# A change to a kernel

A Trainium2 kernel in raw Bass. Each change is traced through the code before it is run; then its result is given, and at the end why.

## The inputs

From the reference program:

~~~python
D_MODEL = 2048
BATCH = 1
SEQ = 512
DEPTH = 1
N_MIXERS = 4
N_SWA = (DEPTH + 3) // N_MIXERS
N_RWKV = (DEPTH + 2) // N_MIXERS
N_MLSTM = (DEPTH + 1) // N_MIXERS
N_FOX = DEPTH // N_MIXERS
SWA_HEAD_DIM = 64
SWA_HEADS = D_MODEL // SWA_HEAD_DIM
SWA_KV_HEADS = SWA_HEADS // 8
SWA_GROUP = SWA_HEADS // SWA_KV_HEADS
SWA_WIDTH = SWA_HEADS * SWA_HEAD_DIM
SWA_KV_WIDTH = SWA_KV_HEADS * SWA_HEAD_DIM
SWA_IN = 2 * SWA_WIDTH + 2 * SWA_KV_WIDTH
SWA_WINDOW = 128
SWA_BLOCK = 128
REL_BUCKETS = 32
REL_MAX_DIST = 128
RWKV_HEAD_DIM = 64
RWKV_HEADS = D_MODEL // RWKV_HEAD_DIM
RWKV_DECAY_LORA = 96
RWKV_AAA_LORA = 96
RWKV_N_MIX = 6
MLSTM_HEADS = 8
MLSTM_V_DIM = D_MODEL // MLSTM_HEADS
MLSTM_QK_DIM = MLSTM_V_DIM // 2
MLSTM_QK_WIDTH = MLSTM_HEADS * MLSTM_QK_DIM
MLSTM_V_WIDTH = MLSTM_HEADS * MLSTM_V_DIM
MLSTM_IN = 2 * MLSTM_QK_WIDTH + 3 * MLSTM_V_WIDTH + 2 * MLSTM_HEADS
MLSTM_CHUNK = 128
FOX_HEAD_DIM = 64
FOX_HEADS = D_MODEL // FOX_HEAD_DIM
FOX_BLOCK = 128
def setup_inputs(seed=0):
    out = dict(first_inputs(seed))
    for name, value in second_inputs(seed + 1).items():
        if name != "x":
            out[name + "_2"] = value
    return out
def setup_inputs(seed=0):
    import zlib
    import numpy as np
    out = dict(_drawn_inputs(seed))
    spreads = {}
    factors = {'swa_norm': 4.499,
     'swa_q_gain': 8.0,
     'swa_k_gain': 8.0,
     'swa_sinks': 8.0,
     'norm_w_2': 3.905,
     'q_norm_w_2': 8.0,
     'k_norm_w_2': 7.46,
     'lambda_q1_2': 4.056,
     'lambda_k1_2': 2.952,
     'subln_w_2': 8.0}
    for name, (base, spread) in spreads.items():
        noise = np.random.default_rng([zlib.crc32(name.encode()), seed]).standard_normal(out[name].shape)
        drawn = base * np.exp(spread * noise) if base else spread * noise
        out[name] = __import__('jax').numpy.asarray(drawn.astype(out[name].dtype))
    for name, factor in factors.items():
        out[name] = (out[name] * factor).astype(out[name].dtype)
    return out
~~~

## The kernel

This version passes the check below. Parts that the changes do not touch are left out, as marked.

~~~python
import math
from contextlib import ExitStack
import numpy as np
import concourse.bass as bass
from concourse import mybir
P = 128
TOK = 512
META = 16
ALL = META + TOK
D = 2048
KC = D // P
NB = TOK // P
QTR = KC // 4
POINTS = 8
HEADS, KV, HD = 32, 4, 64
# ... lines 16 to 18 left out
UNITS = 4
BUCKETS, MAX_DIST = 32, 128
REL_COLS = 3 * P - 1
# ... lines 22 to 46 left out
    before = (k < m).astype(f)
# ... lines 48 to 69 left out
def build(nc, x, rel_bias, norm1, w_in1, q_gain1, k_gain1, sinks, w_out1, meta, norm2, w_in2, q_gain2, k_gain2,
          lq1, lk1, lq2, lk2, subln, w_out2, c_mats, c_rope, c_causal, c_strict, c_rel, rel_rows, x1, out):
    with ExitStack() as ctx:
        def sb(name, shape, dt=F32, scope=ctx):
            return scope.enter_context(nc.sbuf_tensor(name, shape, dt))
        def sem(name):
            return ctx.enter_context(nc.semaphore(name))
# ... lines 77 to 81 left out
        mixed = sb("mixed", [P, KC, TOK])
        rows = mixed[:, :, :].rearrange("p (t a) n -> p t (a n)", t=NB)
        mats = sb("mats", [P, 4, P])
        ident, head_ones, ones, before = (mats[:, i, :] for i in range(4))
# ... lines 86 to 90 left out
        eps = sb("eps", [P, 2])
        chain_raw = sb("chain_raw", [P, ALL])
        shared = ExitStack()
        qd = sb("qd", [P, 2, TOK], F32R, scope=shared)
        shared.close()
        chain_sq = sb("chain_sq", [P, ALL])
        chain_rs = sb("chain_rs", [P, ALL])
        gate_e = sb("gate_e", [P, TOK])
        shared = ExitStack()
        gate_raw = sb("gate_raw", [P, TOK], scope=shared)
        y_col = sb("y_col", [P, TOK], scope=shared)
        shared.close()
        shared = ExitStack()
        kd_h = sb("kd_h", [P, 2, TOK], F32R, scope=shared)
        shared.close()
        lk_l = sb("lk_l", [P, TOK], F32R)
        later_h = sb("later_h", [P, TOK], F32R)
        one = ExitStack()
        rel = ExitStack()
        relw = sb("relw", [BUCKETS, HEADS], scope=rel)
# ... lines 111 to 130 stand in the diff
        two = ctx
        rope = sb("rope", [P, 2, ALL], scope=two)
        causal = sb("causal", [P, ALL], scope=two)
        rs2 = sb("rs2", [P, ALL], scope=two)
# ... lines 135 to 150 left out
        shared = ExitStack()
        pT2 = sb("pT2", [P, TOK], scope=shared)
        strict = pT2[:, 0:3 * P].rearrange("p (n m) -> p n m", n=3)
        shared.close()
        lk_h = sb("lk_h", [P, TOK], F32R, scope=two)
        shared = ExitStack()
        kd_l = sb("kd_l", [P, 2, TOK], F32R, scope=shared)
        shared.close()
# ... lines 159 to 169 left out
        G = ps("G", [P, 4, TOK])
        S = ps("S", [P, 2, TOK])
        T = ps("T", [P, TOK])
        O = ps("O", [P, TOK])
        raw_in = [sem(f"raw_in{i}") for i in range(2)]
        raw_late = [sem(f"raw_late{i}") for i in range(2)]
        sbq_in = sem("sbq_in")
        mats_in, c_in, c2_in, m_in, x_in = sem("mats_in"), sem("c_in"), sem("c2_in"), sem("m_in"), [sem(f"x_in{t}") for t in range(NB)]
        sets_ok = sem("sets_ok")
        w_hi, w_lo, tile_done = sem("w_hi"), sem("w_lo"), sem("tile_done")
        sq_act, sq_dve, rs_done, diag_ok, rs1_mm, rs1_ok = (
            sem(n) for n in ("sq_act", "sq_dve", "rs_done", "diag_ok", "rs1_mm", "rs1_ok"))
        gain_in, gain_t, gain_ok = sem("gain_in"), sem("gain_t"), sem("gain_ok")
        t_done, x_hi, x_lo = sem("t_done"), sem("x_hi"), sem("x_lo")
        meta_rows, meta_t, meta_f, meta_hi, meta_lo = (
# ... lines 185 to 199 stand in the diff
        sq_col, sq_sum, chunk_free, n2_stat, n2_rs = (
            sem(n) for n in ("sq_col", "sq_sum", "chunk_free", "n2_stat", "n2_rs"))
        m_sq, m_ssq, m_rs = (sem(n) for n in ("m_sq", "m_ssq", "m_rs"))
        e_raw = sem("e_raw")
        y_in, y_raw, y_t, y_sum, y_out = ([sem("y_in0"), sem("y_in1")], sem("y_raw"), sem("y_t"), sem("y_sum"),
                                          [sem("y_out0"), sem("y_out1")])
        lam_mid, lam_ok = sem("lam_mid"), sem("lam_ok")
        used = {n: sem("used_" + n) for n, *_ in TILES2}
        n_evict = sem("n_evict")
        n_raw, n_stat, n_ln, n_rs, n_kn, n_rot, n_mid = (
            sem(n) for n in ("n_raw", "n_stat", "n_ln", "n_rs", "n_kn", "n_rot", "n_mid"))
        v_raw, v_t = sem("v_raw"), sem("v_t")
        e_gate = sem("e_gate")
        d_sm, d_smn, d_min, d_s, d_neg, d_exp, d_mid, d_w, d_t, d_pT, d_pv, d_tm, d_ptm, d_pvm = (
            sem("d_" + n) for n in ("sm", "smn", "min", "s", "neg", "exp", "mid", "w", "t", "pT", "pv", "tm",
                                    "ptm", "pvm"))
        d_sq, d_stat, d_ln, d_rs, d_norm, d_out = (sem("d_" + n) for n in ("sq", "stat", "ln", "rs", "norm", "out"))
        b_z, b_abs, b_e, b_ln, b_sp, b_lk, b_c, b_a, b_pv, b_zero, b_sum, b_kh, b_kl, b_lh, b_ll, b_out = (
            sem("b_" + n) for n in ("z", "abs", "e", "ln", "sp", "lk", "c", "a", "pv", "zero", "sum", "kh", "kl", "lh", "ll",
                                    "out"))
        exact_ok = sem("exact_ok")
        df_hi, df_lo = sem("df_hi"), sem("df_lo")
        def after(eng, s, value):
            if not isinstance(value, int) or value > 0:
                eng.wait_ge(s, value)
# ... lines 225 to 231 left out
        ds = bass.ds
# ... lines 233 to 248 left out
        SWA_T = {7: 0, 9: 1, 11: 2, 13: 3}
# ... lines 250 to 259 left out
        def _(sp):
            def weights(tile, slot, w_v, col):
                for part, s in enumerate((raw_in[slot], raw_late[slot])):
                    c = slice(part * KC // 2, part * KC // 2 + KC // 2)
                    after(sp, w_lo, 4 * (tile - 2) + 2 * part + 2)
                    sp.dma_start(raw[:, slot, c, :], w_v[:, c, ds(col, P)]).then_inc(s, 16)
# ... lines 266 to 339 left out
        def _(pool):
# ... lines 341 to 368 left out
            def sinks_of(i, g):
                u = 4 * i + g
                after(pool, a_es, 8 * (u - 1))
                pool.tensor_copy(sink_u[:, g % 2, :, :], sink[:, :, ds(8 * g + 2 * i, 2)]).then_inc(sinku_ok, 1)
# ... lines 373 to 380 left out
            pool.wait_ge(a_out, 8 * UNITS)
            pool.dma_start(metar[:, :], meta).then_inc(m_in, 16)
            pool.dma_start(strict, c_strict.rearrange("k p m -> p k m")).then_inc(m_in, 16)
            for n, v in enumerate((lq1, lk1, lq2, lk2)):
                pool.dma_start(lamv[:, n, :], v.rearrange("(a n) -> a n", a=1).broadcast_to([P, HD])).then_inc(m_in, 16)
            pool.dma_start(rope[:, :, :], c_rope.rearrange("k p m -> p k m")).then_inc(c2_in, 16)
            pool.dma_start(causal[:, :], c_causal).then_inc(c2_in, 16)
            def sb_query_weights(h):
                after(pool, w_lo, 4 * (T_HEAD + 8 * h + SBQ - 2) + 4)
                pool.dma_start(raw[:, 0, :, :], w2_v[:, :, ds(P * h, P)]).then_inc(sbq_in, 16)
# ... lines 391 to 394 left out
        def _(pe):
# ... lines 396 to 415 left out
            def x_bank(c):
                return S[:, c % 2, :] if c % 4 < 2 else G[:, c % 4, :]
# ... lines 418 to 431 left out
            pe.transpose(T[:, 0:2 * KC], gain_rows, ident[0:2 * KC, 0:2 * KC]).then_inc(gain_t, 1)
            for c in range(4):
                x_transpose_in(c)
            def first_factors():
                pe.wait_ge(diag_ok, NB)
                for t in range(NB):
                    mm = pe.matmul(O[:, P * t:P * t + P], ones, diag[:, t, :], start=True, stop=True)
                mm.then_inc(rs1_mm, 1)
                pe.wait_ge(c_in, 16 * 12)
# ... lines 441 to 447 stand in the diff
                if g == KV // 2:
                    pe.wait_ge(rel_ok, 1)
                else:
                    pe.wait_ge(kv_v, 2)
                for t in range(NB):
                    mm = pe.transpose(T[:, P * t:P * t + P], chain_raw[:, P * t:P * t + P], ident)
                mm.then_inc(kv_t, 1)
            for g in range(KV):
                def at_point(p, g=g):
                    if g == 1 and p == 3:
                        first_factors()
                    if 0 < g <= KV // 2 and p == 5:
                        key_stat(g - 1)
                    if g > KV // 2 and p == 5:
                        value_transpose(g - 1)
                if g == 1:
                    pe.wait_ge(x_lo, KC)
# ... lines 465 to 471 stand in the diff
                mm.then_inc(q_stat, 1)
            def swa_scores(u, g, j):
                a, width = (0, P) if j == 0 else (P * (j - 1), 2 * P)
                if j == 0:
                    after(pe, q_lo, 2 * u + 2)
                    pe.wait_ge(kv_lo, 2 * KV)
                after(pe, a_ev, 4 * u + j - 1)
                for hh in range(2):
                    q_block = qs[:, hh, P * j:P * j + P]
                    dst = S[:, j % 2, 2 * P * hh:2 * P * hh + width]
                    pe.matmul(dst, q_block, kh2[:, g, a:a + width], start=True, stop=False)
                    mm = pe.matmul(dst, q_block, kl2[:, g, a:a + width], start=False, stop=True)
# ... lines 484 to 490 stand in the diff
                        b = 2 * s + hh
# ... lines 492 to 498 stand in the diff
                elif j == 2:
                    after(pe, a_out, 2 * u)
# ... lines 501 to 509 stand in the diff
                    swa_stat(u)
                if m in SWA_T:
                    swa_transpose(u, SWA_T[m])
                if m in SWA_S:
# ... lines 514 to 516 left out
            def swa_window(i, g, attend):
                u, gp = 4 * i + g, window(i, g)[1]
                def query_step(p):
                    if attend:
                        swa_step(u - 1, gp, 8 + p)
# ... lines 522 to 533 stand in the diff
                swa_window(0, g, attend=g > 0)
            for i in range(1, UNITS):
                for g in range(KV):
                    swa_window(i, g, attend=True)
            for m in range(8, 16):
                swa_step(4 * UNITS - 1, 3, m)
            def x_transpose(c, half):
                after(pe, r_in[half], 8 * (c - half) + 16)
                after(pe, r_col, c)
                src = chain_sq if half else chain_raw
                for t in range(NB):
                    mm = pe.transpose(T[:, P * t:P * t + P], src[:, P * t:P * t + P], ident)
                mm.then_inc(r_t, 1)
            def meta_transpose():
                pe.wait_ge(meta_rows, 1)
                pe.wait_ge(a_out, 8 * UNITS)
                for c in range(KC):
                    mm = pe.transpose(O[:, META * c:META * c + META], metar[:, P * c:P * c + P], ident[0:META, 0:META])
                mm.then_inc(meta_t, 1)
            def out1_tile(i, half, last=False):
                c = 2 * i + half
                first = isinstance(c, int) and c == 0
                if first:
# ... lines 557 to 563 stand in the diff
                        x_transpose(c, half)
                    if p == 6 and isinstance(c, int) and c == 2:
                        meta_transpose()
                gemm(T_OUT1 + c, half, [G[:, half, :]], PLAIN, at_point,
                     (lambda k: pe.wait_ge(split_lo, k + 1)) if first else None, chunk_free if last else None)
# ... lines 569 to 576 left out
            def out_transpose(c, half):
                src = chain_rs if half else y_col
                after(pe, y_raw, c + 1)
                after(pe, y_sum, c)
                for t in range(NB):
                    mm = pe.transpose(T[:, P * t:P * t + P], src[:, P * t:P * t + P], ident)
# ... lines 583 to 612 left out
            def value_rows(two, count, first, rest):
# ... lines 614 to 616 left out
                pe.transpose(G[0:META, two[1], 0:P], chain_raw[:, rest:rest + META], ident).then_inc(v_t, 1)
# ... lines 618 to 677 left out
            def sb_step(h, m):
# ... lines 679 to 690 left out
                if m in SB_C:
# ... lines 692 to 695 left out
                    masked, of = sb_mask(n)
# ... lines 697 to 753 left out
        def _(act):
# ... lines 755 to 771 left out
            def split(pair, slot, quarter, loaded):
# ... lines 773 to 778 left out
                A(wh[:, slot, q, :], raw[:, slot, q, :], ACT.Copy).then_inc(w_hi, 1)
# ... lines 780 to 782 left out
            def x_bank(c):
                return S[:, c % 2, :] if c % 4 < 2 else G[:, c % 4, :]
            def x_hi_of(c):
                act.wait_ge(t_done, c + 1)
                A(xh[:, c, META:ALL], x_bank(c), ACT.Copy, scale=gnorm[:, 0, c:c + 1]).then_inc(x_hi, 1)
# ... lines 788 to 806 left out
            A(rstd[:, 0, 0:NB], ssq[:, 0, 0:NB], ACT.Ln, bias=eps[:, 0:1], scale=1.0 / D).then_inc(rs_done, 1)
            act.wait_ge(rs_done, 1)
            A(rstd[:, 0, 0:NB], rstd[:, 0, 0:NB], ACT.Exp, scale=-0.5).then_inc(rs_done, 1)
            act.wait_ge(rs1_mm, 1)
# ... lines 811 to 827 stand in the diff
                        key_square(g - 1)
                    if m == 6 and g <= KV // 2:
# ... lines 830 to 837 stand in the diff
                if isinstance(u, int) and u == 0:
                    act.wait_ge(rs1_mm, 1)
                act.wait_ge(kv_stat, KV // 2)
                after(act, q_stat, u)
                A(chain_sq[:, 0:TOK], G[:, 0, :], ACT.Square).then_inc(q_sq, 1)
                for hh in range(2):
                    A(qs[HD * hh:HD * hh + HD, hh, :], G[HD * hh:HD * hh + HD, 0, :], ACT.Copy).then_inc(q_hi, 1)
            def q_rstd(u):
                after(act, q_var, u + 1)
                A(rq[:, 1, :], rq[:, 0, :], ACT.Ln).then_inc(q_ln, 1)
                after(act, q_ln, u + 1)
                after(act, a_ev, 4 * u)
                A(rq[:, 1, :], rq[:, 1, :], ACT.Exp, scale=-0.5).then_inc(q_rs, 1)
            def swa_evict(u, j):
                width = P if j == 0 else 2 * P
                after(act, a_s, 4 * u + j + 1)
# ... lines 854 to 856 left out
                after(act, a_t, 4 * u + j - 1)
                for hh in range(2):
                    n = 2 * j + hh
                    mm = A(p1[:, 2 * (j % 2) + hh, 0:width], S[:, j % 2, 2 * P * hh:2 * P * hh + width], ACT.Copy,
                           scale=rq[:, 1, n:n + 1])
                mm.then_inc(a_ev, 1)
            def swa_exp(u, g, j):
                width = P if j == 0 else 2 * P
                for hh in range(2):
                    n = 2 * j + hh
                    p = p1[:, 2 * (j % 2) + hh, 0:width]
                    after(act, a_neg, 8 * u + n + 1)
                    A(p, p, ACT.Exp, bias=st1[:, n, 0:1], scale=-1.0, accum_out=st1[:, n, 1:2]).then_inc(a_exp, 1)
                    after(act, sinku_ok, u + 1)
                    A(st1[:, n, 2:3], sink_u[:, g % 2, 1, hh:hh + 1], ACT.Exp, bias=st1[:, n, 0:1]).then_inc(a_es, 1)
            def swa_pT(u, j):
                width = 2 * P if j == 0 else 4 * P
# ... lines 874 to 879 stand in the diff
                A(gate_e[:, :], gate_in[:, :], ACT.Exp, scale=-1.0).then_inc(g_act, 1)
                after(act, g_act, 3 * u + 1)
                A(gate_e[:, :], gate_e[:, :], ACT.Ln, bias=1.0).then_inc(g_act, 1)
            def gate_sigmoid(u):
                after(act, g_act, 3 * u + 2)
                A(gate_e[:, :], gate_e[:, :], ACT.Exp, scale=-1.0).then_inc(g_act, 1)
            def swa_step(u, g, m):
                if m == 0:
                    q_split(u)
                if m == 2:
# ... lines 890 to 895 stand in the diff
                    swa_exp(u, g, SWA_S[m - 2])
                if m == 9:
                    gate_exp(u)
                if m == 11:
                    gate_sigmoid(u)
            def swa_window(i, g, attend):
                u = 4 * i + g
# ... lines 903 to 908 stand in the diff
                    swa_step(u, g, m)
                    if m % 2 == 0:
                        split(T_UNIT // 2 + u + 1, 0, m // 2, unit_loaded(u + 1, 0))
            for g in range(KV):
                swa_window(0, g, attend=g > 0)
            for i in range(1, UNITS):
                for g in range(KV):
                    swa_window(i, g, attend=True)
            for m in range(8, 16):
                swa_step(4 * UNITS - 1, 3, m)
            def mixed_hi():
                for c in range(KC):
                    A(xh[:, c, META:ALL], mixed[:, c, :], ACT.Copy).then_inc(split_hi, 1)
            def x_column(c, half):
                after(act, r_t, c + 1)
                after(act, x1_sum, c - 1)
                A((gate_e if half else chain_rs)[:, 0:TOK], T[:, :], ACT.Copy).then_inc(r_col, 1)
            def x1_square(c, half):
                after(act, x1_sum, c + 1)
                after(act, sq_sum, c - 1)
                A((y_col if half else gate_raw)[:, :], mixed[:, ds(c, 1), :].rearrange("p a n -> p (a n)"),
                  ACT.Square).then_inc(sq_col, 1)
            def x1_hi(c):
                act.wait_ge(chunk_free, c + 1) if c < KC - 1 else act.wait_ge(tile_done, T_OUT1 + KC)
                act.wait_ge(x1_sum, c + 1)
                A(xh[:, c, META:ALL], mixed[:, c, :], ACT.Copy, scale=gnorm[:, 1, c:c + 1]).then_inc(x_hi, 1)
# ... lines 935 to 949 left out
            def meta_rstd():
                act.wait_ge(m_ssq, 1)
                r = rstd[0:META, 1, 0:1]
                A(r, ssq[0:META, 1, 2:3], ACT.Ln, bias=eps[0:META, 0:1], scale=1.0 / D).then_inc(m_rs, 1)
                act.wait_ge(m_rs, 1)
                A(r, r, ACT.Exp, scale=-0.5).then_inc(m_rs, 1)
            def second_constants():
                act.wait_ge(lam_mid, 2)
                A(lam[:, 2:4], lam[:, 0:2], ACT.Exp).then_inc(lam_mid, 1)
                for n, m in enumerate((ident, strict[:, 0, :], strict[:, 1, :], strict[:, 2, :])):
                    A(exact[:, n, :], m, ACT.Copy).then_inc(exact_ok, 1)
            def meta_hi_part():
                act.wait_ge(meta_f, 1)
                A(xh[:, :, 0:META], later[:, 0:META * KC].rearrange("p (c m) -> p c m", c=KC), ACT.Copy).then_inc(meta_hi, 1)
            act.wait_ge(tile_done, T_OUT1)
            act.wait_ge(a_out, 8 * UNITS)
# ... lines 966 to 989 left out
            def finish(h, ti, p):
                name, _, two, _ = TILES2[ti]
                if name in ("dfq", "dfk"):
                    count = 2 * h + ti + 1
                    if p == 0:
# ... lines 995 to 997 left out
                        width = ALL if ti else TOK
                        A(chain_sq[:, 0:width], chain_raw[:, 0:width], ACT.Square).then_inc(n_raw, 1)
                    if p == 3:
# ... lines 1001 to 1005 left out
                        width = TOK if ti == 0 else ALL
                        A(chain_rs[:, 0:width], chain_rs[:, 0:width], ACT.Exp, scale=-0.5).then_inc(n_rs, 1)
                    if p == 5:
                        buf, width = (dfk, ALL) if ti else (dfq, TOK)
# ... lines 1010 to 1034 left out
            def df_split(h, p):
                if p == 3:
                    after(act, used["dfq"], h + 1)
                    after(act, used["dfk"], h + 1)
                    for c in range(2):
                        lo, hi = HD * c, HD * c + HD
                        A(qd[lo:hi, c, :], dfq[lo:hi, :], ACT.Copy).then_inc(df_hi, 1)
                if p in (4, 5):
                    after(act, b_c, 5 * h)
                    c = p - 4
                    lo, hi = HD * c, HD * c + HD
                    for to in (lo, HD - lo):
                        A(kd_h[to:to + HD, c, :], dfk[lo:hi, META:ALL], ACT.Copy).then_inc(df_hi, 1)
                if p == 6:
                    after(act, d_sm, h)
                    for c in range(2):
                        lo, hi = HD * c, HD * c + HD
                        for to in (lo, HD - lo):
                            A(kd_m[to:to + HD, c, 0, :], dfk[lo:hi, 0:META], ACT.Copy).then_inc(df_hi, 1)
            def df_step(h, m):
                if m in DF_EXP:
                    n = DF_EXP[m]
                    j = n // 2
                    width = META + P * (j + 1)
# ... lines 1059 to 1168 left out
        def _(dve):
            V = nc.vector
            def split(pair, slot, quarter):
                dve.wait_ge(w_hi, 4 * (2 * pair + slot) + quarter + 1)
                q = slice(QTR * quarter, QTR * quarter + QTR)
                V.tensor_tensor(wl[:, slot, q, :], raw[:, slot, q, :], wh[:, slot, q, :].bitcast(F32),
                                ALU.subtract).then_inc(w_lo, 1)
            V.memset(ssq[:, :, :], 1.0)
            V.memset(eps[:, 0:1], EPS)
            V.memset(eps[:, 1:2], SUBLN_EPS).then_inc(sets_ok, 1)
            def row_sum(t):
                V.tensor_tensor_reduce(kl2[:, :, :].rearrange("p a b -> p (a b)"), rows[:, t, :], rows[:, t, :], 1.0, 0.0,
                                       ALU.mult, ALU.add, ssq[:, 0, t:t + 1]).then_inc(sq_dve, 1)
            def x_bank(c):
                return S[:, c % 2, :] if c % 4 < 2 else G[:, c % 4, :]
            def x_lo_of(c):
                dve.wait_ge(x_hi, c + 1)
                V.scalar_tensor_tensor(out=xl[:, c, META:ALL], in0=x_bank(c), scalar=gnorm[:, 0, c:c + 1],
                                       in1=xh[:, c, META:ALL].bitcast(F32), op0=ALU.mult,
                                       op1=ALU.subtract).then_inc(x_lo, 1)
            dve.wait_ge(gain_t, 1)
            V.tensor_copy(gnorm[:, :, :].rearrange("p n c -> p (n c)"), T[:, 0:2 * KC]).then_inc(gain_ok, 1)
# ... lines 1191 to 1203 left out
            for t in range(NB):
                V.tensor_scalar(diag[:, t, :], ident, rstd[:, 0, t:t + 1], None, ALU.mult).then_inc(diag_ok, 1)
            V.tensor_scalar(row_eps[:, :], ssq[:, 0, 0:NB], EPS / D, EPS * EPS, ALU.mult, ALU.add)
            dve.wait_ge(c_in, 16 * 12)
            V.tensor_tensor(gains[:, 1:2], gains[:, 1:2], gains[:, 0:1], ALU.mult)
            V.tensor_scalar(gains[:, 2:3], gains[:, 2:3], HD ** -0.5, None, ALU.mult)
            V.tensor_scalar(gains[:, 4:5], gains[:, 4:5], 1.0 - LAM_INIT, None, ALU.mult)
            V.tensor_scalar(sink[:, 0, :], sink[:, 1, :], -1.0, None, ALU.mult).then_inc(sink_ok, 1)
            dve.wait_ge(rel_mm, 1)
            V.scalar_tensor_tensor(out=relb[:, :], in0=T[0:HEADS, 0:REL_COLS], scalar=HD ** 0.5, in1=relc[:, 1, :],
                                   op0=ALU.mult, op1=ALU.add).then_inc(rel_ok, 1)
            def kv_evict(g):
                dve.wait_ge(tile_done, g + 1)
                dve.wait_ge(rs1_ok, 1)
                if 0 < g <= KV // 2:
                    dve.wait_ge(kv_n, g)
                elif g:
# ... lines 1221 to 1227 stand in the diff
                                       in1=chain_rs[:, 0:TOK], op0=ALU.mult, op1=ALU.mult).then_inc(kv_n, 1)
            def key_split(c):
                for a in range(2):
                    g, lo, hi = 2 * c + a, HD * a, HD * a + HD
                    for half in range(2):
                        dve.wait_ge(kv_hi, 2 * g + 1 + half)
                        V.tensor_tensor(kl2[HD * half:HD * half + HD, g, :], qn[lo:hi, :], kh2[lo:hi, g, :].bitcast(F32),
                                        ALU.subtract).then_inc(kv_lo, 1)
# ... lines 1236 to 1243 stand in the diff
                        kv_evict(g - 1)
                    if m == 7:
                        if g <= KV // 2:
                            key_finish(g - 1)
                            key_split(g - 1)
# ... lines 1249 to 1252 left out
            def swa_bias(i, u, g, j):
                width = P if j == 0 else 2 * P
# ... lines 1255 to 1257 left out
                after(dve, a_ev, 4 * u + j + 1)
                for hh in range(2):
                    n = 2 * j + hh
                    p = p1[:, 2 * (j % 2) + hh, 0:width]
# ... lines 1262 to 1267 stand in the diff
                    n = 2 * j + hh
# ... lines 1269 to 1291 stand in the diff
                V.tensor_tensor(sg1[:, :], gate_in[:, :], gate_e[:, :], ALU.mult).then_inc(g_ok, 1)
            def gate_evict(u):
                after(dve, tile_done, T_UNIT + 2 * u + 2)
                after(dve, g_ok, u)
                V.tensor_tensor(gate_in[:, :], G[:, 1, :], rs1[:, :], ALU.mult).then_inc(g_ev, 1)
            def swa_step(i, u, g, m):
                if m == 0:
                    for hh in range(2):
                        lo, hi = HD * hh, HD * hh + HD
                        after(dve, q_hi, 2 * u + 1 + hh)
                        V.tensor_tensor(qs[HD - lo:P - lo, hh, :], G[lo:hi, 0, :], qs[lo:hi, hh, :].bitcast(F32),
                                        ALU.subtract).then_inc(q_lo, 1)
                if m == 2:
                    after(dve, q_stat, u + 1)
                    after(dve, q_ln, u)
                    of = lambda t: t.rearrange("p (j h) -> p j h", j=NB)
# ... lines 1308 to 1313 stand in the diff
                    swa_bias(i, u, g, SWA_S[m - 1])
                if m == 8:
                    gate_evict(u)
                if m == 12:
# ... lines 1318 to 1320 left out
            def swa_window(i, g, attend):
                u = 4 * i + g
                ip, gp = window(i, g)
                for m in range(8):
                    if attend:
                        swa_step(ip, u - 1, gp, 8 + m)
                    elif m == 3:
                        kv_evict(KV - 1)
                    elif m == 7:
# ... lines 1330 to 1336 left out
            for g in range(KV):
                swa_window(0, g, attend=g > 0)
            for i in range(1, UNITS):
# ... lines 1340 to 1343 left out
            def mixed_lo(base):
                for c in range(KC):
                    dve.wait_ge(split_hi, base + c + 1)
                    V.tensor_tensor(xl[:, c, META:ALL], mixed[:, c, :], xh[:, c, META:ALL].bitcast(F32),
                                    ALU.subtract).then_inc(split_lo, 1)
            def x1_add(c, half):
# ... lines 1350 to 1353 left out
                V.tensor_tensor(mixed[:, ds(c, 1), :].rearrange("p a n -> p (a n)"), G[:, half, :],
                                (gate_e if half else chain_rs)[:, 0:TOK], ALU.add).then_inc(x1_sum, 1)
            def x1_squares(c, half):
# ... lines 1357 to 1360 left out
                else:
                    dve.wait_ge(sq_sum, c)
                    V.tensor_tensor(x1_sq[:, :], x1_sq[:, :], sq, ALU.add).then_inc(sq_sum, 1)
            def x1_lo(c):
                dve.wait_ge(x_hi, KC + c + 1)
                V.scalar_tensor_tensor(out=xl[:, c, META:ALL], in0=mixed[:, c, :], scalar=gnorm[:, 1, c:c + 1],
                                       in1=xh[:, c, META:ALL].bitcast(F32), op0=ALU.mult,
                                       op1=ALU.subtract).then_inc(x_lo, 1)
# ... lines 1369 to 1375 left out
            def meta_scale():
                dve.wait_ge(m_sq, 2)
                V.tensor_tensor(ssq[0:META, 1, 2:3], ssq[0:META, 1, 0:1], ssq[0:META, 1, 1:2], ALU.add).then_inc(m_ssq, 1)
                dve.wait_ge(m_rs, 2)
                V.tensor_scalar(metar, metar, rstd[0:META, 1, 0:1], None, ALU.mult).then_inc(meta_rows, 1)
                V.memset(rs2[:, 0:META], 1.0)
            def lambda_of():
                for n in range(2):
                    V.tensor_tensor_reduce(lamv[:, 2 * n, :], lamv[:, 2 * n, :], lamv[:, 2 * n + 1, :], 1.0, 0.0,
                                           ALU.mult, ALU.add, lam[:, n:n + 1]).then_inc(lam_mid, 1)
# ... lines 1386 to 1429 left out
            def finish(h, ti, p):
                name, _, two, _ = TILES2[ti]
                if name in ("dfq", "dfk"):
                    count = 2 * h + ti + 1
                    buf = dfk if ti else dfq
                    width = ALL if ti else TOK
# ... lines 1436 to 1474 left out
            def df_split(h, p):
                if p == 4:
                    for c in range(2):
                        lo, hi = HD * c, HD * c + HD
# ... lines 1479 to 1481 left out
                if p in (5, 6):
                    c = p - 5
                    lo, hi = HD * c, HD * c + HD
# ... lines 1485 to 1488 left out
                if p == 7:
                    for c in range(2):
                        lo, hi = HD * c, HD * c + HD
# ... lines 1492 to 1495 left out
            def df_step(h, m):
# ... lines 1497 to 1504 left out
                if m in DF_S:
                    n = DF_S[m]
                    width = P * (n // 2 + 1)
# ... lines 1508 to 1515 left out
                if m in DF_W:
                    j = DF_W[m]
                    width = META + P * (j + 1)
# ... lines 1519 to 1541 left out
            def sb_step(h, m):
# ... lines 1543 to 1555 left out
                if m in SB_LK:
# ... lines 1557 to 1565 left out
                    masked, of = sb_mask(n)
# ... lines 1567 to 1650 left out
~~~

## The check

Each version is built for the chip and then run in the instruction-level simulator with its race detector on. The run must end, and the outputs must be finite and agree with the reference within bounds. A version can fail by a data race, a semaphore race, a deadlock, NaN or inf, wrong values, a read of memory that it has not written, or a refusal by the build. The simulator fills memory that was never written with NaN and refuses most reads of bytes that still belong to an earlier tile.

## Change 1, to the kernel above

~~~diff
--- before.py
+++ after.py
@@ -111,20 +111,23 @@
         relc = sb("relc", [BUCKETS, 2, REL_COLS], scope=rel)
         rel.close()
         p1 = sb("p1", [P, 4, 2 * P], scope=one)
-        relb = sb("relb", [HEADS, REL_COLS], scope=one)
         sink = sb("sink", [P, 2, HEADS], scope=one)
         sink_u = sb("sink_u", [P, 2, 2, 2], scope=one)
         bias = sb("bias", [P, 2, 2, 2 * P], scope=one)
         kh2 = sb("kh2", [P, KV, TOK], F32R, scope=one)
         kl2 = sb("kl2", [P, KV, TOK], F32R, scope=one)
-        v2 = sb("v2", [P, KV, NB, 2, HD], scope=one)
-        qn = sb("qn", [P, TOK], scope=one)
+        v2 = sb("v2", [P, KV, NB, 2, HD], F32R, scope=one)
+        shared = ExitStack()
+        qn = sb("qn", [P, TOK], scope=shared)
+        shared.close()
+        pT1_l = sb("pT1_l", [P, 2, 4 * P], F32R, scope=one)
         qs = sb("qs", [P, 2, TOK], F32R, scope=one)
         sg1 = sb("sg1", [P, TOK], scope=one)
-        pT1 = sb("pT1", [P, 2, 4 * P], scope=one)
+        pT1 = sb("pT1", [P, 2, 4 * P], F32R, scope=one)
         st1 = sb("st1", [P, 8, 8], scope=one)
         rq = sb("rq", [P, 2, 2 * NB], scope=one)
         rs1, gate_in = gate_raw, y_col
+        relb = mixed[0:HEADS, KC - 1, 0:REL_COLS]
         gain_rows = gate_e[0:2 * KC, 0:P]
         diag = sg1[:, :].rearrange("p (t n) -> p t n", t=NB)
         one.close()
@@ -185,15 +188,16 @@
             sem(n) for n in ("meta_rows", "meta_t", "meta_f", "meta_hi", "meta_lo"))
         rel_mm, rel_ok, rel_out = sem("rel_mm"), sem("rel_ok"), sem("rel_out")
         sink_ok, sinku_ok, bias_in = sem("sink_ok"), sem("sinku_ok"), [sem(f"bias_in{i}") for i in range(2)]
-        kv_raw, kv_stat, kv_ln, kv_rs, kv_n, kv_t, kv_v, kv_hi, kv_lo = (
-            sem(n) for n in ("kv_raw", "kv_stat", "kv_ln", "kv_rs", "kv_n", "kv_t", "kv_v", "kv_hi", "kv_lo"))
+        kv_act, kv_stat, kv_n, kv_t, kv_v, kv_hi, kv_lo = (
+            sem(n) for n in ("kv_act", "kv_stat", "kv_n", "kv_t", "kv_v", "kv_hi", "kv_lo"))
         kv_ev = sem("kv_ev")
         q_sq, q_stat, q_var, q_ln, q_rs, q_hi, q_lo = (
             sem(n) for n in ("q_sq", "q_stat", "q_var", "q_ln", "q_rs", "q_hi", "q_lo"))
         g_ev, g_act, g_ok = sem("g_ev"), sem("g_act"), sem("g_ok")
         a_ev = sem("a_ev")
-        a_s, a_neg, a_exp, a_es, a_mid, a_p, a_t, a_pT, a_pv, a_out = (
-            sem(n) for n in ("a_s", "a_neg", "a_exp", "a_es", "a_mid", "a_p", "a_t", "a_pT", "a_pv", "a_out"))
+        a_s, a_neg, a_exp, a_es, a_mid, a_p, a_t, a_pT, a_pl, a_pv, a_fold, a_out = (
+            sem(n) for n in ("a_s", "a_neg", "a_exp", "a_es", "a_mid", "a_p", "a_t", "a_pT", "a_pl", "a_pv", "a_fold",
+                             "a_out"))
         split_hi, split_lo = sem("split_hi"), sem("split_lo")
         r_in, r_t, r_col, x1_sum, x1_out = ([sem("r_in0"), sem("r_in1")], sem("r_t"), sem("r_col"), sem("x1_sum"),
                                             sem("x1_out"))
@@ -441,7 +445,7 @@
                 pe.wait_ge(gain_ok, 1)
                 pe.matmul(T[0:HEADS, 0:REL_COLS], relw[:, :], relc[:, 0, :], start=True, stop=True).then_inc(rel_mm, 1)
             def key_stat(c):
-                pe.wait_ge(kv_raw, c + 1)
+                pe.wait_ge(kv_act, 3 * c + 1)
                 pe.matmul(G[:, c, :], head_ones, chain_sq[:, 0:TOK], start=True, stop=True).then_inc(kv_stat, 1)
             def value_transpose(g):
                 pe.wait_ge(kv_ev, g + 1)
@@ -465,7 +469,7 @@
                 gemm(T_KV + g, g % 2, [G[:, g, :]], PLAIN, at_point, next_chunk if g == 0 else None)
             def swa_stat(u):
                 after(pe, q_sq, u + 1)
-                after(pe, a_pT, 4 * u)
+                after(pe, a_pl, 4 * u)
                 for j in range(NB):
                     mm = pe.matmul(G[:, 2, 2 * j:2 * j + 2], chain_sq[:, P * j:P * j + P], head_ones[:, 0:P:HD],
                                    start=True, stop=True)
@@ -484,7 +488,7 @@
                 mm.then_inc(a_s, 1)
             def swa_transpose(u, j):
                 after(pe, a_p, 8 * u + 2 * j + 2)
-                after(pe, a_pT, 4 * u + j - 1)
+                after(pe, a_pl, 4 * u + j - 1)
                 dst = G[:, 2, :] if j % 2 else T[:, :]
                 for s in range(1 if j == 0 else 2):
                     for hh in range(2):
@@ -492,7 +496,7 @@
                         mm = pe.transpose(dst[:, P * b:P * b + P], p1[:, 2 * (j % 2) + hh, P * s:P * s + P], ident)
                 mm.then_inc(a_t, 1)
             def swa_values(u, g, j):
-                after(pe, a_pT, 4 * u + j + 1)
+                after(pe, a_pl, 4 * u + j + 1)
                 if j == 0:
                     pe.wait_ge(kv_v, KV)
                     after(pe, a_out, 2 * u - 1)
@@ -501,9 +505,10 @@
                 dst = (G[:, 3, :] if j >= 2 else O[:, :])[:, 2 * P * (j % 2):2 * P * (j % 2) + 2 * P]
                 blocks = [0] if j == 0 else [j - 1, j]
                 for s, b in enumerate(blocks):
-                    mm = pe.matmul(dst, v2[:, g, b, :, :].rearrange("p a n -> p (a n)"),
-                                   pT1[:, j % 2, 2 * P * s:2 * P * s + 2 * P], start=(s == 0),
-                                   stop=(s == len(blocks) - 1))
+                    for part in (pT1, pT1_l):
+                        mm = pe.matmul(dst, v2[:, g, b, :, :].rearrange("p a n -> p (a n)"),
+                                       part[:, j % 2, 2 * P * s:2 * P * s + 2 * P], start=(s == 0 and part is pT1),
+                                       stop=(s == len(blocks) - 1 and part is pT1_l))
                 mm.then_inc(a_pv, 1)
             def swa_step(u, g, m):
                 if m == 2:
@@ -522,12 +527,12 @@
                     elif p == 5:
                         value_transpose(KV - 1)
                 if isinstance(u, int) and u < 2:
-                    pe.wait_ge(kv_ln, u + 1)
+                    pe.wait_ge(kv_act, 3 * u + 2)
                 after(pe, q_lo, 2 * u)
                 after(pe, q_sq, u)
                 gemm(T_UNIT + 2 * u, 0, [G[:, 0, :]], PLAIN, query_step)
                 if isinstance(u, int) and u == 0:
-                    pe.wait_ge(kv_ln, 2)
+                    pe.wait_ge(kv_act, 5)
                 after(pe, g_ev, u)
                 gemm(T_UNIT + 2 * u + 1, 1, [G[:, 1, :]], PLAIN, lambda p: swa_step(u, g, p))
             for g in range(KV):
@@ -557,7 +562,7 @@
                     pe.wait_ge(q_lo, 2 * 4 * UNITS)
                     pe.wait_ge(q_sq, 4 * UNITS)
                     pe.wait_ge(g_ev, 4 * UNITS)
-                    pe.wait_ge(a_pT, 4 * 4 * UNITS)
+                    pe.wait_ge(a_pl, 4 * 4 * UNITS)
                 after(pe, x1_sum, c - 1)
                 def at_point(p):
                     if p == 4:
@@ -811,17 +816,22 @@
             A(rs1[:, :], O[:, :], ACT.Copy).then_inc(rs1_ok, 1)
             def key_square(c):
                 act.wait_ge(kv_ev, c + 1)
-                A(chain_sq[:, 0:TOK], chain_raw[:, 0:TOK], ACT.Square).then_inc(kv_raw, 1)
+                A(chain_sq[:, 0:TOK], chain_raw[:, 0:TOK], ACT.Square).then_inc(kv_act, 1)
             def key_rstd(c):
                 act.wait_ge(kv_stat, c + 1)
-                A(chain_rs[:, 0:TOK], G[:, c, :], ACT.Ln, bias=eps[:, 0:1], scale=1.0 / HD).then_inc(kv_ln, 1)
-                act.wait_ge(kv_ln, c + 1)
-                A(chain_rs[:, 0:TOK], chain_rs[:, 0:TOK], ACT.Exp, scale=-0.5).then_inc(kv_rs, 1)
+                A(chain_rs[:, 0:TOK], G[:, c, :], ACT.Ln, bias=eps[:, 0:1], scale=1.0 / HD).then_inc(kv_act, 1)
+                act.wait_ge(kv_act, 3 * c + 2)
+                A(chain_rs[:, 0:TOK], chain_rs[:, 0:TOK], ACT.Exp, scale=-0.5).then_inc(kv_act, 1)
             def key_split(c):
                 act.wait_ge(kv_n, c + 1)
                 for a in range(2):
                     for half in (a, 1 - a):
                         A(kh2[HD * half:HD * half + HD, 2 * c + a, :], qn[HD * a:HD * a + HD, :], ACT.Copy).then_inc(kv_hi, 1)
+            def value_high(v):
+                act.wait_ge(kv_t, v + 1)
+                for a in range(2):
+                    A(v2[:, 2 * v + a, :, 0:1, :], T[:, :].rearrange("p (t a n) -> p t a n", t=NB, a=2)[:, :, a:a + 1, :],
+                      ACT.Copy).then_inc(kv_hi, 1)
             for g in range(1, KV):
                 for m in range(POINTS):
                     if m == 4 and g <= KV // 2:
@@ -830,8 +840,8 @@
                         key_rstd(g - 1)
                     if m % 2 == 0:
                         split((g + 1) // 2, (g + 1) % 2, m // 2, kv_loaded(g + 1))
-                    if m == 7 and g <= KV // 2:
-                        key_split(g - 1)
+                    if m == 7:
+                        key_split(g - 1) if g <= KV // 2 else value_high(0)
             def q_split(u):
                 after(act, tile_done, T_UNIT + 2 * u + 1)
                 after(act, a_s, 4 * u)
@@ -874,6 +884,10 @@
                 after(act, a_t, 4 * u + j + 1)
                 after(act, a_pv, 4 * u + j - 1)
                 A(pT1[:, j % 2, 0:width], (G[:, 2, :] if j % 2 else T[:, :])[:, 0:width], ACT.Copy).then_inc(a_pT, 1)
+            def swa_fold(u, half):
+                after(act, a_pv, 4 * u + 2 * half + 2)
+                after(act, a_out, 2 * u + half)
+                A(chain_rs[0:HD, 0:TOK], (G[HD:P, 3, :] if half else O[HD:P, :]), ACT.Copy).then_inc(a_fold, 1)
             def gate_exp(u):
                 after(act, g_ev, u + 1)
                 after(act, g_ok, u)
@@ -890,6 +904,8 @@
                     q_rstd(u)
                 if m in SWA_T:
                     swa_pT(u, SWA_T[m])
+                if m in (12, 15):
+                    swa_fold(u, m // 15)
                 if m in SWA_S:
                     swa_evict(u, SWA_S[m])
                 if m - 2 in SWA_S:
@@ -903,6 +919,8 @@
                 for m in range(8):
                     if attend:
                         swa_step(u - 1, window(i, g)[1], 8 + m)
+                    elif m == 7:
+                        value_high(1)
                     if m % 2 == 0:
                         split(T_UNIT // 2 + u, 1, m // 2, unit_loaded(u, 1))
                 for m in range(8):
@@ -1221,7 +1239,7 @@
                     dve.wait_ge(kv_t, g - KV // 2)
                 V.tensor_tensor(chain_raw[:, 0:TOK], G[:, g, :], rs1[:, :], ALU.mult).then_inc(kv_ev, 1)
             def key_finish(c):
-                dve.wait_ge(kv_rs, c + 1)
+                dve.wait_ge(kv_act, 3 * c + 3)
                 if c:
                     dve.wait_ge(kv_lo, 4 * c)
                 V.scalar_tensor_tensor(out=qn[:, :], in0=chain_raw[:, 0:TOK], scalar=gains[:, 1:2],
@@ -1236,8 +1254,10 @@
             def value_rows(v):
                 dve.wait_ge(kv_t, v + 1)
                 for a in range(2):
-                    V.tensor_copy(v2[:, 2 * v + a, :, :, :], T[:, :].rearrange("p (t a n) -> p t a n", t=NB, a=2)[:, :, a:a + 1, :]
-                                  .broadcast_to([P, NB, 2, HD])).then_inc(kv_v, 1)
+                    g = 2 * v + a
+                    dve.wait_ge(kv_hi, 2 * KV + g + 1)
+                    V.tensor_tensor(v2[:, g, :, 1:2, :], T[:, :].rearrange("p (t a n) -> p t a n", t=NB, a=2)[:, :, a:a + 1, :],
+                                    v2[:, g, :, 0:1, :].bitcast(F32), ALU.subtract).then_inc(kv_v, 1)
             for g in range(1, KV):
                 for m in range(POINTS):
                     if m == 3:
@@ -1262,6 +1282,12 @@
                     V.tensor_tensor_reduce(p, p, bias[:, g % 2, hh, 2 * P - width:2 * P], -HD ** -0.5,
                                            sink_u[:, g % 2, 0, hh:hh + 1], ALU.add, ALU.min,
                                            st1[:, n, 0:1]).then_inc(a_neg, 1)
+            def swa_low(u, j):
+                width = 2 * P if j == 0 else 4 * P
+                after(dve, a_pT, 4 * u + j + 1)
+                after(dve, a_pv, 4 * u + j - 1)
+                V.tensor_tensor(pT1_l[:, j % 2, 0:width], (G[:, 2, :] if j % 2 else T[:, :])[:, 0:width],
+                                pT1[:, j % 2, 0:width].bitcast(F32), ALU.subtract).then_inc(a_pl, 1)
             def swa_scale(u, j):
                 width = P if j == 0 else 2 * P
                 for hh in range(2):
@@ -1269,23 +1295,26 @@
                     p = p1[:, 2 * (j % 2) + hh, 0:width]
                     after(dve, a_es, 8 * u + n + 1)
                     V.tensor_tensor(st1[:, n, 3:4], st1[:, n, 1:2], st1[:, n, 2:3], ALU.add).then_inc(a_mid, 1)
-                    after(dve, a_mid, 16 * u + 2 * n + 1)
+                    after(dve, a_mid, 18 * u + 2 * n + 1)
                     V.reciprocal(st1[:, n, 4:5], st1[:, n, 3:4]).then_inc(a_mid, 1)
-                    after(dve, a_mid, 16 * u + 2 * n + 2)
+                    after(dve, a_mid, 18 * u + 2 * n + 2)
                     V.tensor_scalar(p, p, st1[:, n, 4:5], None, ALU.mult).then_inc(a_p, 1)
             def swa_out(i, u, g, half):
+                after(dve, a_fold, 2 * u + half + 1)
+                src = (G[:, 3, :] if half else O[:, :]).rearrange("p (b a n) -> p b a n", b=2, a=2)
+                low = chain_rs[:, 0:TOK].rearrange("p (b a n) -> p b a n", b=2, a=2)
+                of = lambda t: t.rearrange("p (b n) -> p b n", b=2)
+                cols = slice(2 * P * half, 2 * P * half + 2 * P)
+                for hh in range(2):
+                    mm = V.tensor_tensor(
+                        of(mixed[HD * hh:HD * hh + HD, 4 * g + i, cols]),
+                        src[0:HD, :, hh:hh + 1, :].rearrange("p b a n -> p b (a n)"),
+                        low[0:HD, :, hh:hh + 1, :].rearrange("p b a n -> p b (a n)"), ALU.add)
+                mm.then_inc(a_mid, 1)
                 after(dve, g_ok, u + 1)
-                after(dve, a_pv, 4 * u + 2 * half + 2)
-                src = (G[:, 3, :] if half else O[:, :]).rearrange("p (b a n) -> p b a n", b=2, a=2)
-                for hh in range(2):
-                    lo, hi = HD * hh, HD * hh + HD
-                    of = lambda t: t.rearrange("p (b n) -> p b n", b=2)
-                    mm = V.tensor_tensor(
-                        of(mixed[lo:hi, ds(4 * g + i, 1), 2 * P * half:2 * P * half + 2 * P]
-                           .rearrange("p a n -> p (a n)")),
-                        src[lo:hi, :, hh:hh + 1, :].rearrange("p b a n -> p b (a n)"),
-                        of(sg1[lo:hi, 2 * P * half:2 * P * half + 2 * P]), ALU.mult)
-                mm.then_inc(a_out, 1)
+                after(dve, a_mid, 18 * u + 17 + half)
+                V.tensor_tensor(mixed[:, 4 * g + i, cols], mixed[:, 4 * g + i, cols], sg1[:, cols],
+                                ALU.mult).then_inc(a_out, 1)
             def gate_finish(u):
                 after(dve, g_act, 3 * u + 3)
                 after(dve, a_out, 2 * u)
@@ -1308,6 +1337,8 @@
                     V.scalar_tensor_tensor(out=of(rq[:, 0, :]), in0=of(G[:, 2, 0:2 * NB]), scalar=1.0 / HD,
                                            in1=row_eps[:, :].rearrange("p (j a) -> p j a", a=1).broadcast_to([P, NB, 2]),
                                            op0=ALU.mult, op1=ALU.add).then_inc(q_var, 1)
+                if m in SWA_T:
+                    swa_low(u, SWA_T[m])
                 if m - 3 in SWA_S:
                     swa_scale(u, SWA_S[m - 3])
                 if m - 1 in SWA_S:
~~~

### Trace

1. Inventory of the diff.
- Allocation: `relb` becomes a view of `mixed[0:HEADS, KC - 1, ...]`. `v2` and `pT1` become F32R. `qn` is closed at once, so `pT1_l` starts on its bytes.
- Semaphores: `kv_raw/kv_ln/kv_rs` merge into `kv_act`; `a_pl` and `a_fold` are new.
- PE: waits on `a_pT` become `a_pl`, waits on the old key semaphores become `kv_act`, and `swa_values` does two matmuls per block.
- ACT: `value_high` (T, `kv_hi`) and `swa_fold` (O/G3 into `chain_rs`) are new.
- DVE: `value_rows` subtracts, `swa_low` is new, `swa_out` adds and then multiplies, and `a_mid` strides by 18.

2. Does `relb` destroy x rows? Chunk 15 is the tail of `rows[:, 3, :]`. DVE writes it after `rel_mm`, issued in `first_factors` at g=1. All sixteen x chunks were transposed on PE before that, since g=1 waits `x_lo` ≥ KC. The row sums fed `rstd` and `diag` earlier, so their reads are over. The next write of chunk 15 by `swa_out` needs 4g+i=15, so g=3, i=3, u=15. The DMA lines that take `relb` out are left out, but the bias chain behind unit 0 depends on them. Size is 383 of 512 columns in F32. Closed.

3. Can `pT1_l` overwrite live `qn`? `qn` is 2048 bytes and `pT1_l` 4096. Last readers are both `key_split(1)`. The first write is `swa_low(0,0)`, behind `a_pT` ≥ 1, which comes from `a_t`, `a_p`, scores, and finally `pe.wait_ge(kv_lo, 2 * KV)` = 8. DVE's subtractions waited for ACT's copies through `kv_hi` ≤ 8. Both readers are ordered before it. By the tensors' sizes alone, growth in scope `one` is 4096 − 2048 − 1532 = 516 bytes; the total cannot be formed. `relw` plus `relc` take 128 + 3064 = 3192 bytes, still under the 4096 of `p1`.

4. `kv_act`, only ACT increments: c=0 gives 1 (square), 2 (Ln), 3 (Exp); c=1 gives 4, 5, 6. Waits: `key_stat` 1 and 4, the Exp 2 and 5, `key_finish` 3 and 6, PE reuse of G0 and G1 at 2 and 5. Each names the right increment.

5. `kv_hi`: key copies give 1..8. `value_high(0)` gives 9, 10 and `value_high(1)` 11, 12. `value_rows` waits 8+g+1, with g=2v+a, so 9..12. ACT order is g=1, g=2, then g=3 m=7, then window 0 m=7, so the mapping holds.
Liveness: `value_high(0)` needs `kv_t` 1, produced at PE g=3 p=5 from `kv_ev` 3. The second transpose needs `kv_v` ≥ 2, which needs 9 and 10. ACT's fourth weight split precedes m=7. No cycle.

6. Is T shared safely? After `kv_hi` = 9, DVE reads T columns for a=0 while ACT may still copy T for a=1. Nothing orders these two. Both are reads, with disjoint columns but the same bank and quadrants. The Trainium skill (PSUM page) says such read-read overlap raises a collision on silicon. As data, neither writes T and v2 slots g and g+1 are disjoint, so no byte changes under a reader. The Trainium skill does not say whether the simulator's detector reports two readers. This remains open as a risk.

7. T writes: the next `value_transpose` waits `kv_v` 2, after both readers. `swa_transpose(0,0)` waits `a_p`, which DVE issues after `value_rows(1)`; that waited `kv_hi` 12. Closed.

8. Probability parts. At j, `swa_pT` writes `pT1` and DVE subtracts it from the same bank after `a_pT` 4u+j+1. ACT's next read uses the other bank. Slot j%2 reuse is held by `a_pv` 4u+j−1, meaning values(j−2) completed: u=0, j=2 needs 1; j=3 needs 2; u=15, j=3 needs 62. PE transposing j waits `a_pl` 4u+j−1, so both readers of the bank are over. `swa_stat(u)` waits 4u. Output phase waits 64.

9. Values. The stationary operand is [high | low], both halves F32R, 128 columns, moving 256. Rows 0:64 collect Vh(Ph+Pl), rows 64:128 Vl(Ph+Pl). For j=0 start falls on `pT1`, stop on `pT1_l`; for two blocks start is s=0 high and stop s=1 low. All v2 halves are written before the PE's `kv_v` ≥ 4.

10. Fold. ACT copies O[64:128] or G3[64:128] into `chain_rs[0:64]` after `a_pv` 4u+2 or 4u+4. Reuse is held by `a_out` 2u+half: u=0 gives 0 and 1, u=15 gives 30 and 31. DVE then adds PSUM rows 0:64 and SBUF rows 0:64, one PSUM input, both at partition 0. Columns split as (b,a,n)=(2,2,128); hh picks the head. Earlier `chain_rs` readers ended at `kv_n`. PE rewrites O at unit u after `a_out` 2u−1 and G3 after 2u. Later rewriting of `chain_rs` by `x_column` follows the wait for 32.

11. `a_mid`: scales give 18u+1..16, outs 17 and 18. `swa_scale` precedes the m==12 branch in `swa_step`. Transpose points 7..13 need scale j before them, so j=3 is at 12 or earlier. The calls of `swa_out` are left out; with fold at m=12 and 15 they fit at or after 12. u=1 starts at 19 with wait 19, correct. The multiply waits 18u+17+half for the second add, and DVE finishes in order, so both halves of `mixed` stand.

12. Liveness of the tail: ACT m=12 needs values(1), which need `a_pl` from DVE m=9. ACT m=15 needs values(3), fed by DVE m=13, and `a_out` 2u+1 from `swa_out(0)`, fed by the m=12 fold. Gate Exp at ACT m=11 precedes. No cycle appears.

13. Weighing: counts, lifetimes and shapes close. The riskiest new access is the pair of unordered reads of T in `value_high`/`value_rows`; later writes there are closed by `dve.wait_ge(kv_hi, 2 * KV + g + 1)` and `kv_v`. If the detector counts two readers of one bank, a data race is what comes first; otherwise the version is expected to pass.

Verdict before the run: it passes the check (chance of passing: 66 in 100).

### Result

The version failed with a data race.

~~~text
PsumBankConflict: PSUM bank conflict (core 0): DVE READ(T) and the earlier Activation READ(T) both use PSUM bank 6, partitions 0-31, and nothing orders them: the earlier instruction is Activation instruction #59 and engine DVE is only synchronized with Activation instructions through #58.
Prior Instruction I-6555 : ACT Activation out=[dt.float32r@v2_set+512:[[2048, 128], [128, 4], [1, 64]]] in=[dt.float32@T_set+64:[[512, 128], [128, 4], [1, 64]], 0, 1, 0] func=ActivationFunctionType.Copy  update:S[kv_hi]++1
Current Instruction I-9291 : DVE TensorTensor wait:S[kv_hi]>=9 out=[dt.float32r@v2_set+64:[[2048, 128], [128, 4], [1, 64]]] in=[dt.float32@T_set:[[512, 128], [128, 4], [1, 64]], dt.float32@v2_set:[[2048, 128], [128, 4], [1, 64]]] op=AluOpType.subtract  update:S[kv_v]++1
~~~

## Trying a fix

Step 6 found this fault. Activation #59 is `value_high`'s a=1 copy of T; `kv_hi` >= 9 counts only the a=0 copy, #58. `value_rows` must wait for the pair's second count, 2 * KV + 2 * v + 2. The same line covers the second value pair.

~~~diff
--- before.py
+++ after.py
@@ -1256,5 +1256,5 @@
                 for a in range(2):
                     g = 2 * v + a
-                    dve.wait_ge(kv_hi, 2 * KV + g + 1)
+                    dve.wait_ge(kv_hi, 2 * KV + 2 * v + 2)
                     V.tensor_tensor(v2[:, g, :, 1:2, :], T[:, :].rearrange("p (t a n) -> p t a n", t=NB, a=2)[:, :, a:a + 1, :],
                                     v2[:, g, :, 0:1, :].bitcast(F32), ALU.subtract).then_inc(kv_v, 1)
~~~

The waits become 10 for v=0 and 12 for v=1, so both ACT reads of T end before either DVE read. ACT issues both copies after one `kv_t` wait and needs nothing from DVE between them, so no cycle arises; the next transpose still waits for `kv_v`. No storage is added. The remaining risk is a later fault in `swa_low`, `swa_fold` or `swa_out`, some of whose call lines are left out, but their printed counts close. Chance of passing: 79 in 100.

The patched version passed the check.

The pass confirms that the reported pair of reads is ordered and that no later fault in this check was hidden behind it; the patched version was not run on a chip. The patch cures the fault: both `value_high` copies of a pair now end before either subtraction reads T. It gives up only the overlap that was the conflict, and the one line, run for both v, mends the second pair too.

## Why change 1 failed

Two engines may not access one PSUM bank in the same quadrant at once, reads against reads included, as the Trainium skill's PSUM page states; the message reports one such pair. Before the change only DVE copied T into `v2`, in its own queue order; `kv_t` and `kv_v` ordered it against the PE. On a chip, that page measured ScalarE and VectorE reads colliding, with status 1004 and mostly wrong data; harm is likely if the two overlap.

The trace in hindsight. Step 6 found exactly this pair: "after `kv_hi` = 9, DVE reads T columns for a=0 while ACT may still copy T for a=1. Nothing orders these two." It then left the pair open as a risk because "no byte changes under a reader". The assumption left unchecked was that unchanged bytes might satisfy the check. The PSUM page, which the step itself cites, counts reads against reads as a collision, so the unordered pair was already a hazard on the chip and the forecast should have been a failure.

Step 13 repeated the error in the weighing. It called the pair unordered and still gave a pass 66 in 100, although the `kv_hi` wait that it cites is one copy short for the a=0 read of each pair.

The counts in steps 4, 5 and 8 hold, as does the stride of 18 in step 11. Elsewhere the change orders its two readers of a bank, `swa_low` by `a_pT` and `swa_out` by `a_fold`.

To carry over. When a change makes two engines access one PSUM bank in the same quadrant in several pieces, check that every pair of their accesses there is ordered one way or the other, not just the pairs that carry data. Disjoint columns and read-only access do not excuse an unordered pair.
